# A change to a kernel

A Trainium2 kernel in raw Bass. Each change is traced through the code before it is run; then its result is given, and at the end why.

## The inputs

From the reference program:

~~~python
D_MODEL = 1024
BATCH = 1
SEQ = 256
DEPTH = 1
DEC_BATCH = 1
DEC_SEQ = 1024
PAST_LEN = 128
GRID_W = 64
NA_HEADS = 8
NA_HEAD_DIM = 64
NA_WIDTH = NA_HEADS * NA_HEAD_DIM
NA_KH_MAX = 8
NA_KW = 16
HG_HEADS = 4
HG_HEAD_DIM = 128
HG_WIDTH = HG_HEADS * HG_HEAD_DIM
HG_CHUNK = 64
N_EXPERTS = 16
EC_FACTOR = 2
D_FF = 2 * D_MODEL
IN_WIDTH = 3 * NA_WIDTH + 5 * HG_WIDTH + 2 * D_MODEL
ALPHA = (2 * DEPTH) ** 0.25
BETA = (8 * DEPTH) ** -0.25
LN_EPS = 1e-5
RMS_EPS = 1e-6
NEG_BIG = -1e30
F_MIN = 1e-30
kernel_name = 'hybrid_na_hgrn2_ec_encoder'
_drawn_inputs = setup_inputs
def setup_inputs(seed: int = 0) -> dict:
    key = jax.random.key(seed)
    ks = jax.random.split(key, 21)
    nrm = lambda k, shape, s: jax.random.normal(k, shape, jnp.float32) * s
    return {
        'x_prompt': nrm(ks[0], (BATCH, SEQ, D_MODEL), 1.0),
        'x_sample': nrm(ks[1], (DEC_BATCH, DEC_SEQ, D_MODEL), 1.0),
        'ln_in_g': 1.0 + nrm(ks[2], (D_MODEL,), 0.02),
        'ln_in_b': nrm(ks[3], (D_MODEL,), 0.02),
        'w_in': nrm(ks[4], (DEPTH, D_MODEL, IN_WIDTH), D_MODEL ** -0.5),
        'na_rpb': nrm(ks[5], (DEPTH, NA_HEADS, 2 * NA_KH_MAX - 1, 2 * NA_KW - 1), 0.1),
        'hg_lb_fwd': nrm(ks[6], (DEPTH, HG_WIDTH), 0.1),
        'hg_lb_bwd': nrm(ks[7], (DEPTH, HG_WIDTH), 0.1),
        'hg_norm_g': 1.0 + nrm(ks[8], (DEPTH, HG_WIDTH), 0.02),
        'w_branch_na': nrm(ks[9], (DEPTH, NA_WIDTH, D_MODEL), NA_WIDTH ** -0.5),
        'w_branch_hg': nrm(ks[10], (DEPTH, HG_WIDTH, D_MODEL), HG_WIDTH ** -0.5),
        'w_out': nrm(ks[11], (DEPTH, D_MODEL, D_MODEL), BETA * D_MODEL ** -0.5),
        'ln1_g': 1.0 + nrm(ks[12], (DEPTH, D_MODEL), 0.02),
        'ln1_b': nrm(ks[13], (DEPTH, D_MODEL), 0.02),
        'w_router': nrm(ks[14], (DEPTH, D_MODEL, N_EXPERTS), D_MODEL ** -0.5),
        'w_gate_e': nrm(ks[15], (DEPTH, N_EXPERTS, D_MODEL, D_FF), D_MODEL ** -0.5),
        'w_up_e': nrm(ks[16], (DEPTH, N_EXPERTS, D_MODEL, D_FF), D_MODEL ** -0.5),
        'w_down_e': nrm(ks[17], (DEPTH, N_EXPERTS, D_FF, D_MODEL), BETA * D_FF ** -0.5),
        'ln2_g': 1.0 + nrm(ks[18], (DEPTH, D_MODEL), 0.02),
        'ln2_b': nrm(ks[19], (DEPTH, D_MODEL), 0.02),
    }
def setup_inputs(seed=0):
    import zlib
    import numpy as np
    out = dict(_drawn_inputs(seed))
    spreads = {}
    factors = {'ln_in_b': 2.685,
     'na_rpb': 8.0,
     'hg_norm_g': 8.0,
     'ln1_g': 2.685,
     'ln2_g': 8.401,
     'ln2_b': 8.245,
     'ln1_b': 3.423}
    for name, (base, spread) in spreads.items():
        noise = np.random.default_rng([zlib.crc32(name.encode()), seed]).standard_normal(out[name].shape)
        drawn = base * np.exp(spread * noise) if base else spread * noise
        out[name] = __import__('jax').numpy.asarray(drawn.astype(out[name].dtype))
    for name, factor in factors.items():
        out[name] = (out[name] * factor).astype(out[name].dtype)
    return out
~~~

## The kernel

This version passes the check below. Parts that the changes do not touch are left out, as marked.

~~~python
import math
from contextlib import ExitStack
import concourse.bass as bass
from concourse import mybir
F32 = mybir.dt.float32
F32R = mybir.dt.float32r
I32 = mybir.dt.int32
U32 = mybir.dt.uint32
U8 = mybir.dt.uint8
ACT = mybir.ActivationFunctionType
ALU = mybir.AluOpType
AX = mybir.AxisListType
P = 128
D = 1024
KD = D // P
SEQS = ((0, 256), (256, 1024))
T = 1280
NT = T // P
# ... lines 19 to 23 left out
HGW = HG_HEADS * P
# ... lines 25 to 28 left out
NE = 16
CAPS = (2 * 256 // NE, 2 * 1024 // NE)
# ... lines 31 to 43 left out
        assert self.n in (0, self.per), (self.n, self.per)
# ... lines 45 to 48 left out
class Stage:
# ... lines 50 to 53 left out
    def sb(self, name, shape, dt=F32):
        return self.ctx.enter_context(self.nc.sbuf_tensor(f"{self.name}_{name}", shape, dt))
    def ps(self, name, shape, dt=F32):
        return self.ctx.enter_context(self.nc.psum_tensor(f"{self.name}_{name}", shape, dt))
# ... lines 58 to 110 left out
def stage_front(nc, ident, x, g, b, xln, w_in, h, hT, qk, xs, ws, xT_hi, xT_lo, room, carry,
                stored, bias_on_pool, load_pair):
    NB, XB = len(stored), 3
    units = []
# ... lines 115 to 128 left out
    assert ORDER[0] not in TURNED + HALVED and NT + 2 * LATE + 2 <= N and 2 * NT + 3 * (2 * NT - 1) < N
    with ExitStack() as ctx:
# ... lines 131 to 165 left out
        with nc.Block() as block:
            @block.sync
            def _(sp):
# ... lines 169 to 193 left out
                def store(i):
# ... lines 195 to 248 left out
            def _(pool):
                nc.gpsimd.memset(minus_half[:], -0.5).then_inc(half_made, 1)
                pool.wait_ge(half_made, 1)
                for t in range(NT):
# ... lines 253 to 256 left out
                    nc.gpsimd.tensor_scalar(veps[:, u:u + 1], mv[:, u, 1:2], LN_EPS, None, ALU.add).then_inc(var_eps, 1)
# ... lines 258 to 265 left out
            def _(pe):
                def turn(t):
                    pe.wait_ge(y_ready, t + 1)
                    if t >= 2:
                        pe.wait_ge(x_lo, t - 1)
                    for k in range(KD):
                        last = nc.tensor.transpose(tp[t % 2][:, k * P:(k + 1) * P], y[t % 2][:, k * P:(k + 1) * P],
                                                   ident[:])
                    last.then_inc(y_turned, 1)
# ... lines 275 to 365 left out
            def _(dve):
# ... lines 367 to 385 left out
                def gather_stats(t):
                    dve.wait_ge(measured, 2 * t + 2)
                    nc.vector.bn_aggr(mv[:, t % 2], stats[:, t % 2]).then_inc(var_ready, 1)
                def centre(t):
                    dve.wait_ge(var_ready, t + 1)
                    nc.vector.scalar_tensor_tensor(x_in[t % XB], x_in[t % XB], mv[:, t % 2, 0:1], g_all, ALU.subtract,
                                                   ALU.mult).then_inc(centred, 1)
                def shift(t):
                    dve.wait_ge(centred, t + 1)
                    dve.wait_ge(rstd_ready, t + 1)
                    if t >= 2:
                        dve.wait_ge(y_stored[t % 2], 16 * (t // 2))
                        dve.wait_ge(y_turned, t - 1)
                    nc.vector.scalar_tensor_tensor(y[t % 2], x_in[t % XB], rstd[:, t % 2:t % 2 + 1], b_all, ALU.mult,
                                                   ALU.add).then_inc(y_ready, 1)
# ... lines 401 to 457 left out
SLOTS = 5
# ... lines 459 to 543 left out
def stage_attention(nc, ident, h, qk, table, aT, pair, pair_in, h_stored, h_stores, stored, load_filler, load_first_head):
# ... lines 545 to 550 left out
    SLOTS, PSLOTS = 6, 4
# ... lines 552 to 555 left out
    with ExitStack() as ctx:
# ... lines 557 to 568 left out
        qk_done, biased, exp_done, inverted, normed = (s.sem(n) for n in ("qk_done", "biased", "exp", "inverted", "normed"))
# ... lines 570 to 582 left out
        with nc.Block() as block:
            @block.sync
            def _(sp):
# ... lines 586 to 595 left out
                def store(hp):
                    sp.wait_ge(o_copied, (hp + 1) * PAIRS)
                    sp.dma_start(aT[hp * P:(hp + 1) * P, :], out[:, hp % 2]).then_inc(stored[hp % 2], 16)
# ... lines 599 to 625 left out
            def _(pe):
# ... lines 627 to 641 left out
                def turn(g):
                    pe.wait_ge(normed, g + 1)
                    if g >= TBANKS:
                        pe.wait_ge(p_copied, g - TBANKS + 1)
                    for c in range(0, count_of(g), P):
                        last = nc.tensor.transpose(t_ps[g % TBANKS][:, c:c + P], sc[:, g % SLOTS, c:c + P], ident[:])
                    last.then_inc(p_turned, 1)
# ... lines 649 to 673 left out
            def _(dve):
                def bias(g):
# ... lines 676 to 685 left out
                    nc.vector.tensor_tensor_reduce(
                        as_keys(sc[:, n, 0:count], near), as_keys(s_ps[g % SBANKS][:, 0:count], near), table_of,
                        1.0, -NEG_BIG, ALU.add, ALU.min, nmax[:, n:n + 1]).then_inc(biased, 1)
                def invert(i):
                    dve.wait_ge(exp_done, 2 * i + 2)
                    both = slice(2 * i % SLOTS, 2 * i % SLOTS + 2)
                    nc.vector.reciprocal(inv[:, both], total[:, both]).then_inc(inverted, 1)
# ... lines 693 to 724 left out
            def _(act):
                def exp(g):
                    count, n = count_of(g), g % SLOTS
                    act.wait_ge(biased, g + 1)
                    nc.scalar.activation(sc[:, n, 0:count], sc[:, n, 0:count], ACT.Exp, bias=nmax[:, n:n + 1], scale=-1.0,
                                         accum_out=total[:, n:n + 1]).then_inc(exp_done, 1)
# ... lines 731 to 749 left out
def stage_recurrence(nc, ident, h, hT, xs, ws, lb, lb_in, o, room, carry, filling, o_stored,
# ... lines 751 to 757 left out
    WS, NR, NB = 3, 3, 3
# ... lines 759 to 766 left out
    with ExitStack() as ctx:
# ... lines 768 to 834 left out
        with nc.Block() as block:
# ... lines 836 to 1025 left out
            def _(act):
# ... lines 1027 to 1037 left out
                def gates(p, w):
# ... lines 1039 to 1043 left out
                    for d in range(2):
                        nc.scalar.activation(f[:, d], k[w][:, d], ACT.Sigmoid)
                        nc.scalar.activation(k[w][:, d], k[w][:, d], ACT.Sigmoid, scale=-1.0).then_inc(z_opened, 1)
                    act.wait_ge(q_in[w], 16 * (p // 2) + 16)
                    nc.scalar.activation(qT[w], qT[w], ACT.Silu).then_inc(q_done, 1)
                def scale_gates(p, w, d):
# ... lines 1050 to 1053 left out
                    nc.scalar.activation(f[:, d], f[:, d], ACT.Identity, bias=least, scale=one_less).then_inc(f_scaled, 1)
                    nc.scalar.activation(k[w][:, d], k[w][:, d], ACT.Copy, scale=one_less).then_inc(k_scaled, 1)
# ... lines 1056 to 1096 left out
                def head(hd, w):
# ... lines 1098 to 1113 left out
                    evict(units_until((hd, "added")))
# ... lines 1115 to 1127 left out
            def _(dve):
# ... lines 1129 to 1140 left out
                nc.vector.tensor_scalar(omlb[:], lb[:], -1.0, 1.0, ALU.mult, ALU.add).then_inc(chain, 1)
# ... lines 1142 to 1190 left out
                def states(hd):
                    dve.wait_ge(span_up, (hd + 1) * LEVELS)
                    steps = 0
                    for n, (d, a, count) in enumerate(ki_groups):
                        dve.wait_ge(ds_mm, hd * 2 * NG + n + 1)
                        order = list(range(a, a + count))
                        for c in order if d == 0 else reversed(order):
# ... lines 1198 to 1201 left out
                            add = ring[n % NR][:, (c - a) * P:(c - a + 1) * P]
                            if c in (starts, ends)[d]:
                                nc.vector.tensor_copy(S[:, d, to, :], add).then_inc(s_made, 1)
                            else:
                                nc.vector.scalar_tensor_tensor(S[:, d, to, :], S[:, d, c, :], span_rows(LEVELS)[:, d, c:c + 1],
                                                               add, ALU.mult, ALU.add).then_inc(s_made, 1)
# ... lines 1208 to 1220 left out
SAMPLE_ROWS, PROMPT_ROW = 32 + NE, 64
AFF_ROWS, AFF_COLS = PROMPT_ROW + NE, SEQS[1][1] // 2
def aff_place(t):
    at = t * P - SEQS[1][0]
    if at < 0:
# ... lines 1226 to 1233 stand in the diff
    lanes, cols = slice(0, row.shape[0]), slice(first_col + 8 * r, first_col + 8 * r + 8)
    if op == 0:
        return nc.vector.max(best[lanes, cols], row)
    if op == 1:
        return nc.vector.max_index(at[lanes, cols], best[lanes, cols], row)
    return nc.vector.match_replace(out=row, in_to_replace=best[lanes, cols], in_values=row, imm_value=-1.0)
def stage_mix_out(nc, ident, h, aT, o, norm_g, w_na, w_hg, w_out, xln, g, b, w_router, x1, y, affT, best, found_at,
# ... lines 1241 to 1247 left out
    with ExitStack() as ctx:
# ... lines 1249 to 1259 left out
        x_in, x1_sb = [room[:, 1], room[:, 2]], room[:, 3]
# ... lines 1261 to 1264 left out
        gg, oh = s.sb("gg", [P, HGW]), s.sb("oh", [P, HGW])
        mixt = s.sb("mixt", [P, D])
# ... lines 1267 to 1277 left out
        (w_hi_done, w_lo_done, norm_in, small_in, a_ready, o_ready, g_ready, sg_done, gg_half, gg_done, half_made,
         squared, ss_done, var_done, hstd_done, a_hi, a_lo, scaled, oh_done, oh_turned, o_hi, o_lo, open_done,
         acc_done, weighed, added, m_turned, m_hi_done, m_lo_done) = (s.sem(n) for n in (
             "w_hi_done", "w_lo_done", "norm_in", "small_in", "a_ready", "o_ready", "g_ready", "sg_done", "gg_half",
             "gg_done", "half_made", "squared", "ss_done", "var_done", "hstd_done", "a_hi", "a_lo", "scaled",
             "oh_done", "oh_turned", "o_hi", "o_lo", "open_done", "acc_done", "weighed", "added", "m_turned",
             "m_hi_done", "m_lo_done"))
        (out_done, summed, measured, var_ready, var_eps, rstd_ready, centred, x1_done, y_done, x1_turned, x1_copied,
         lg_done, maxed, exp_done, inverted, aff_done, aff_turned, aff_copied, x1_stored) = (s.sem(n) for n in (
             "out_done", "summed", "measured", "var_ready", "var_eps", "rstd_ready", "centred", "x1_done", "y_done",
             "x1_turned", "x1_copied", "lg_done", "maxed", "exp_done", "inverted", "aff_done", "aff_turned",
# ... lines 1289 to 1299 stand in the diff
        def wait_bank(eng, unit):
            n = place[unit] - 2
            if n < 0:
                return
            kind, t, half = units[n]
            if kind == "oh":
                eng.wait_ge(o_lo, t + 1)
            elif kind == "mix":
# ... lines 1308 to 1317 left out
        def half_of(x):
            return slice(x * 512, (x + 1) * 512)
# ... lines 1320 to 1327 left out
        def raw_block(n):
            if n < SLOTS:
                return room[:, n]
            if n < STAGED:
                return (mixt, g_all, b_all)[n - SLOTS][:]
# ... lines 1333 to 1338 left out
        with nc.Block() as block:
            @block.sync
            def _(sp):
# ... lines 1342 to 1359 left out
                def load_gates(t, x):
                    if t >= 1:
                        sp.wait_ge(added, 2 * t - 1 + x)
                    sp.dma_start(gates[:, x], h[rows(t), COL_GATE:COL_GATE + 2 * D]
                                 .rearrange("p (b n) -> p b n", b=2)[:, :, half_of(x)]).then_inc(gates_in[x], 16)
# ... lines 1365 to 1418 left out
            def _(pe):
                def turn(unit, src, done):
                    wait_bank(pe, unit)
                    for c in range(4):
                        last = nc.tensor.transpose(bank_of(unit)[:, c * P:(c + 1) * P], src[:, c * P:(c + 1) * P],
                                                   ident[:])
                    last.then_inc(done, 1)
                def mix(t, x, branches=(0, 1)):
                    for b in branches:
# ... lines 1428 to 1436 left out
                        for k in range(KB):
# ... lines 1438 to 1440 left out
                            nc.tensor.matmul(to[:], hi, wb_hi[:, b, k, half_of(x)], start=(k == 0), stop=False)
                            nc.tensor.matmul(to[:], hi, wb_lo[:, b, k, half_of(x)], start=False, stop=False)
                            last = nc.tensor.matmul(to[:], lo, wb_hi[:, b, k, half_of(x)], start=False,
                                                    stop=(k == KB - 1))
                        last.then_inc(acc_done, 1)
                def out(t, x):
                    if t >= 1:
                        pe.wait_ge(summed, 2 * t - 1 + x)
                    elif x == 0:
                        pe.wait_ge(f_copied, U)
                    for k in range(KD):
                        if x == 0 and k % 4 == 0:
# ... lines 1453 to 1460 stand in the diff
                        last = nc.tensor.matmul(acc_out[x][:], lo, wo_hi[:, k, half_of(x)], start=False,
                                                stop=(k == KD - 1))
                    last.then_inc(out_done, 1)
                def logits(t):
                    if t == 0:
# ... lines 1466 to 1474 left out
                def turn_aff(t):
                    pe.wait_ge(aff_done, t + 1)
                    nc.tensor.transpose(at, aff[:], ident[:]).then_inc(aff_turned, 1)
# ... lines 1478 to 1491 left out
                pe.wait_ge(oh_done, 1)
                turn(("oh", 0, 0), oh[:], oh_turned)
                fill(U - 1)
                for x in range(2):
                    mix(0, x, (0,))
                for x in range(2):
                    mix(0, x, (1,))
# ... lines 1499 to 1533 stand in the diff
                    act.wait_ge(fx_half, 2 * i + 2)
                    act.wait_ge(f_stored[i % 2], 16 * (i // 2))
                    nc.scalar.activation(fout[i % 2], acc_out[i % 2][:], ACT.Copy).then_inc(f_copied, 1)
                def weight_hi(n):
# ... lines 1538 to 1545 left out
                def open_heads(t):
                    act.wait_ge(g_ready, 16 * t + 16)
                    if t >= 1:
                        act.wait_ge(oh_done, t)
                    nc.scalar.activation(gg[:], g_in[:], ACT.Sigmoid).then_inc(sg_done, 1)
                def copy_a(t):
                    act.wait_ge(a_ready, 16 * t + 16)
                    if t >= 1:
                        act.wait_ge(acc_done, mixed_as(4 * t - 2) + 1)
                    nc.scalar.activation(act_hi[:, 0], a_in[:], ACT.Copy).then_inc(a_hi, 1)
# ... lines 1556 to 1563 stand in the diff
                    for n in range(2):
                        act.wait_ge(m_turned, 2 * t + n + 1)
                        nc.scalar.activation(m_hi[:, 4 * n:4 * n + 4], blocks(bank_of(("mix", t, n))[:]), ACT.Copy)\
                          .then_inc(m_hi_done, 1)
                def scale(t):
                    act.wait_ge(x1_done, t + 1)
                    nc.scalar.activation(x_in[t % 2], x1_sb, ACT.Copy, scale=ALPHA).then_inc(y_done, 1)
                def copy_x1(t):
                    for n in range(2):
                        act.wait_ge(x1_turned, 2 * t + n + 1)
                        if t >= 1:
                            act.wait_ge(lg_done, t)
                        nc.scalar.activation(x1T[:, 4 * n:4 * n + 4], blocks(bank_of(("x1", t, n))[:]), ACT.Copy)\
                          .then_inc(x1_copied, 1)
                def exp(t):
                    act.wait_ge(maxed, t + 1)
                    if t >= 1:
                        act.wait_ge(aff_turned, t)
                    if t == 0:
                        act.wait_ge(aff_cleared, 1)
                    nc.scalar.activation(aff[:, experts_of(t)], lg, ACT.Exp, bias=nmax[:], accum_out=total[:]).then_inc(exp_done, 1)
                for n in range(4):
                    weight_hi(n)
                open_heads(0)
                copy_a(0)
# ... lines 1589 to 1594 left out
                open_gates(0)
                open_heads(1)
                evict(U - 2)
                copy_oh(0)
                evict(U - 1)
                weight_hi(2 * KB)
                weight_hi(2 * KB + 1)
                copy_a(1)
                for n in range(2 * KB + 2, BLOCKS - 3):
                    weight_hi(n)
                copy_oh(1)
# ... lines 1606 to 1625 stand in the diff
                nc.gpsimd.memset(aff[:], 0.0).then_inc(aff_cleared, 1)
                nc.gpsimd.memset(affT[:], -1.0).then_inc(affT_cleared, 1)
                pool.wait_ge(half_made, 1)
                pool.wait_ge(norm_in, 16)
                def prepare(t):
# ... lines 1631 to 1635 left out
                    nc.gpsimd.tensor_scalar(ss[:], ss[:], 1.0 / P, RMS_EPS, ALU.mult, ALU.add).then_inc(var_done, 1)
# ... lines 1637 to 1640 left out
                def add(t, x):
                    pool.wait_ge(weighed, mixed_as(4 * t + 2 * x + 1) + 1)
                    if t >= 1:
                        pool.wait_ge(m_turned, 2 * t)
                    nc.gpsimd.tensor_tensor(mixt[:, half_of(x)], gates[:, x, 0], gates[:, x, 1], ALU.add)\
                      .then_inc(added, 1)
                def invert(t):
                    pool.wait_ge(var_ready, t + 1)
                    nc.gpsimd.tensor_scalar(veps[:], mv[:, 1:2], LN_EPS, None, ALU.add).then_inc(var_eps, 1)
                    pool.wait_ge(var_eps, t + 1)
                    nc.gpsimd.tensor_tensor(rstd[:], veps[:], mhalf[:, 0:1], ALU.pow).then_inc(rstd_ready, 1)
                def store(t):
                    pool.wait_ge(x1_done, t + 1)
                    pool.dma_start(x1[rows(t), :], x1_sb).then_inc(x1_stored, 16)
                    pool.wait_ge(y_done, t + 1)
# ... lines 1656 to 1674 stand in the diff
            @block.vector
            def _(dve):
                def weight_lo(n):
                    dve.wait_ge(w_hi_done, n + 1)
                    if n == 2 * KB:
# ... lines 1680 to 1682 left out
                def prepare(t):
                    dve.wait_ge(o_ready, 16 * t + 16)
                    if t >= 1:
                        dve.wait_ge(oh_turned, t)
                        dve.wait_ge(hstd_done, t)
                    nc.vector.tensor_tensor(oh[:], o_in[:], o_in[:], ALU.mult).then_inc(squared, 1)
                    dve.wait_ge(squared, t + 1)
                    nc.vector.tensor_reduce(ss[:], oh[:].rearrange("p (h c) -> p h c", c=P), AX.X, ALU.add)\
                      .then_inc(ss_done, 1)
                def a_low(t):
                    dve.wait_ge(a_hi, t + 1)
                    nc.vector.tensor_tensor(act_lo[:, 0], a_in[:], act_hi[:, 0].bitcast(F32), ALU.subtract)\
                      .then_inc(a_lo, 1)
                def norm_heads(t):
                    dve.wait_ge(hstd_done, t + 1)
                    dve.wait_ge(ss_done, t + 1)
                    nc.vector.tensor_tensor(oh[:].rearrange("p (h c) -> p h c", c=P),
# ... lines 1700 to 1704 left out
                    nc.vector.tensor_tensor(oh[:], oh[:], gg[:], ALU.mult).then_inc(oh_done, 1)
                def o_low(t):
                    dve.wait_ge(o_hi, t + 1)
                    nc.vector.tensor_tensor(act_lo[:, 1], blocks(bank_of(("oh", t, 0))[:]), act_hi[:, 1].bitcast(F32),
                                            ALU.subtract).then_inc(o_lo, 1)
                def weigh(t, x, b):
                    i = 4 * t + 2 * x + b
                    if b == 0:
                        dve.wait_ge(open_done, 2 * t + x + 1)
                    dve.wait_ge(acc_done, mixed_as(i) + 1)
                    nc.vector.tensor_tensor(gates[:, x, b], acc[i % MIX_BANKS][:], gates[:, x, b], ALU.mult)\
                      .then_inc(weighed, 1)
                def m_low(t):
                    for n in range(2):
                        dve.wait_ge(m_hi_done, 2 * t + n + 1)
                        nc.vector.tensor_tensor(m_lo[:, 4 * n:4 * n + 4], blocks(bank_of(("mix", t, n))[:]),
                                                m_hi[:, 4 * n:4 * n + 4].bitcast(F32), ALU.subtract)\
                          .then_inc(m_lo_done, 1)
                def add_up(t, x):
                    if x == 0:
                        dve.wait_ge(x_ready[t % 2], 16 * (t // 2) + 16)
                    dve.wait_ge(out_done, 2 * t + x + 1)
                    nc.vector.scalar_tensor_tensor(x_in[t % 2][:, half_of(x)], x_in[t % 2][:, half_of(x)], ALPHA,
                                                   acc_out[x][:], ALU.mult, ALU.add).then_inc(summed, 1)
                    dve.wait_ge(summed, 2 * t + x + 1)
                    nc.vector.bn_stats(stats[:, x, :], x_in[t % 2][:, half_of(x)]).then_inc(measured, 1)
                def gather_stats(t):
                    dve.wait_ge(measured, 2 * t + 2)
                    nc.vector.bn_aggr(mv[:], stats[:]).then_inc(var_ready, 1)
                def centre(t):
                    if t == 0:
                        dve.wait_ge(small_in, 48)
                    dve.wait_ge(var_ready, t + 1)
                    nc.vector.scalar_tensor_tensor(x_in[t % 2], x_in[t % 2], mv[:, 0:1], g_all[:], ALU.subtract,
                                                   ALU.mult).then_inc(centred, 1)
                def shift(t):
                    dve.wait_ge(centred, t + 1)
                    dve.wait_ge(rstd_ready, t + 1)
                    if t >= 1:
                        dve.wait_ge(x1_stored, 16 * t)
                        dve.wait_ge(y_done, t)
                        dve.wait_ge(x1_turned, 2 * t)
                    nc.vector.scalar_tensor_tensor(x1_sb, x_in[t % 2], rstd[:], b_all[:], ALU.mult, ALU.add)\
                      .then_inc(x1_done, 1)
                def find_max(t):
                    dve.wait_ge(lg_done, t + 1)
                    nc.vector.tensor_reduce(nmax[:], lg, AX.X, ALU.max, negate=True).then_inc(maxed, 1)
                def normalise(t):
                    dve.wait_ge(exp_done, t + 1)
                    nc.vector.reciprocal(inv[:], total[:]).then_inc(inverted, 1)
                    dve.wait_ge(inverted, t + 1)
                    nc.vector.tensor_scalar(aff[:, experts_of(t)], aff[:, experts_of(t)], inv[:], None, ALU.mult)\
                      .then_inc(aff_done, 1)
                def pick_sample(first, last):
                    for n in range(first, last):
                        if n == 0:
                            dve.wait_ge(aff_copied, SAMPLE_TILES)
                        else:
                            dve.wait_ge(picked, n)
                        pick(nc, n, affT[0:SAMPLE_ROWS, :], best, found_at, CAPS[0]).then_inc(picked, 1)
                def keep(t):
                    dve.wait_ge(aff_turned, t + 1)
                    col = aff_place(MIX_ORDER[t])[1]
                    if t == 0:
                        dve.wait_ge(affT_cleared, 1)
                    nc.vector.tensor_copy(affT[experts_of(t), col:col + P], at[experts_of(t), :]).then_inc(aff_copied, 1)
                for n in range(4):
                    weight_lo(n)
                a_low(0)
                prepare(0)
                for n in range(4, 8):
                    weight_lo(n)
                norm_heads(0)
                o_low(0)
                prepare(1)
                norm_heads(1)
                weigh(0, 0, 0)
                weigh(0, 1, 0)
                a_low(1)
                weight_lo(8)
                weigh(0, 0, 1)
                weight_lo(9)
                weight_lo(10)
                weigh(0, 1, 1)
                o_low(1)
                weight_lo(11)
                weigh(1, 0, 0)
                weight_lo(12)
                weigh(1, 0, 1)
# ... lines 1794 to 1858 stand in the diff
COLS = D // HALVES
STRIP = D // QUADS
PER = 2
KPARTS = KD // PER
INS, DOWNS = 2 * HALVES * KPARTS, NFT // PER
# ... lines 1864 to 1872 left out
def load_piece(sp, ring, w_ready, w_gate, w_up, w_down, g):
    e, n = divmod(g, PIECES)
    if n < INS:
        half, r = divmod(n, SESSION)
        kind, part = divmod(r, KPARTS)
        src, row, col = (w_gate, w_up)[kind], e * D + part * PER * P, half * D
# ... lines 1879 to 1882 left out
def stage_experts(nc, ident, x1, w_gate, w_up, w_down, affT, best, at, gates, picks, gates4, picks4, y, raw, low, between,
                  w_ready, norm_g, norm_b, out):
    CP, CS = CAPS
    G = NE * PIECES
    (_, n_prompt), (first_sample, n_sample) = SEQS
    assert AFF_COLS == n_sample // 2 and n_prompt <= AFF_COLS and EARLY_PICKS <= 3 * JOINT_ROUNDS[0]
    joint_cols = slice(CP + 8 * JOINT_ROUNDS[0], CP + 8 * JOINT_ROUNDS[0] + CP)
    prompt = slice(PROMPT_ROW, AFF_ROWS)
    PICKS = 3 * CS // 8 - 1
    with ExitStack() as ctx:
# ... lines 1893 to 1898 left out
        at_in = [s.sb(f"at_in{n}", [CAPS[n], 1], U32) for n in range(2)]
        at_out = [s.sb(f"at_out{n}", [CAPS[n], 1], U32) for n in range(2)]
        at_fix = [s.sb(f"at_fix{n}", [CAPS[n], 1], U32) for n in range(2)]
# ... lines 1902 to 1916 left out
        strip_ps, turn_ps = s.ps("strip", [P, 2, STRIP]), s.ps("turn", [P, COLS])
# ... lines 1918 to 1924 left out
        out_read, added, at_ready = (s.sem(n) for n in ("out_read", "added", "at_ready"))
# ... lines 1926 to 1954 left out
        with nc.Block() as block:
# ... lines 1956 to 1966 left out
            def _(pool):
# ... lines 1968 to 1973 left out
                def gather_first():
                    for n, (to, done) in enumerate(((rows_p, first_rows), (rows_s, gathered))):
                        pool.wait_ge(listed, n + 1)
                        pool.indirect_dma_start(to[:], None, x1, bass.IndirectOffsetOnAxis(at_in[n][:], 0)).then_inc(done, 16)
                    pool.wait_ge(made, 10)
                def gather(e):
# ... lines 1980 to 1982 left out
                    for n, to in enumerate((rows_p, rows_s)):
                        pool.indirect_dma_start(to[:], None, x1, bass.IndirectOffsetOnAxis(at_in[n][:], 0))\
                            .then_inc(gathered, 16)
                def scatter(e):
                    if e >= 1:
                        pool.wait_ge(added, 32 * e)
# ... lines 1989 to 1992 left out
                    pool.indirect_dma_start(y, bass.IndirectOffsetOnAxis(at_out[1][:], 0), out_s[:], None,
                                            compute_op=ALU.add).then_inc(added, 16)
                    pool.indirect_dma_start(y.rearrange("t (b c) -> (t b) c", c=STRIP), bass.IndirectOffsetOnAxis(at_out4[:], 0),
                                            out_p[:], None, compute_op=ALU.add).then_inc(added, 16)
# ... lines 1997 to 2008 left out
                def take_rstd(j):
                    u, lanes, _ = norm_rows(j)
                    pool.wait_ge(squared, j + 1)
                    nc.gpsimd.tensor_scalar(var[lanes, u:u + 1], square_sum[lanes, u:u + 1], 1.0 / D, LN_EPS, ALU.mult,
                                            ALU.add).then_inc(var_ready, 1)
# ... lines 2014 to 2029 left out
                def finish_rows():
                    pool.wait_ge(row_mv_ready, 2)
                    nc.gpsimd.tensor_scalar(row_var[:], row_mv[:, :, 1], LN_EPS, None, ALU.add).then_inc(row_var_ready, 1)
# ... lines 2033 to 2049 left out
                pool.wait_ge(added, 32 * FIRST)
# ... lines 2051 to 2054 left out
                for j in range(NT):
# ... lines 2056 to 2065 left out
                    if n == 8:
                        pool.wait_ge(added, 32 * (FIRST + 1))
# ... lines 2068 to 2079 left out
                pool.wait_ge(added, 32 * LAST)
# ... lines 2081 to 2100 left out
                pool.drain()
# ... lines 2102 to 2106 left out
            def _(pe):
# ... lines 2108 to 2149 left out
                def session(n):
# ... lines 2151 to 2159 left out
                    for m in range(SESSION):
# ... lines 2161 to 2164 left out
                        for k in range(PER):
                            if r < 2:
                                kind, kk = m // KPARTS, m % KPARTS * PER + k
                                x, start, stop = xT_p[:, kk, :], kk == 0, kk == KD - 1
                            else:
                                kind, f = 0, m * PER + k
# ... lines 2171 to 2176 left out
                def sample_half(g, x, k):
                    e, n = divmod(g, PIECES)
                    if n < INS:
                        half, r = divmod(n, SESSION)
                        kind, part = divmod(r, KPARTS)
# ... lines 2182 to 2373 left out
            def _(dve):
# ... lines 2375 to 2412 left out
                def add_rows(half, n, count):
# ... lines 2414 to 2421 left out
                    nc.vector.scalar_tensor_tensor(rows[:, cols], (gate_ps, down_ps)[n][half][lanes, :], gates[n][:, LAST:NE],
                                                   rows[:, cols], ALU.mult, ALU.add).then_inc(row_added, 1)
                    dve.wait_ge(row_added, count + 1)
                    nc.vector.bn_stats(row_stats[lanes, n, half, :], rows[:, cols]).then_inc(row_measured, 1)
                def gather_stats(n):
                    lanes = slice(0, CAPS[n])
                    dve.wait_ge(row_measured, 2 * n + 2)
                    nc.vector.bn_aggr(row_mv[lanes, n], row_stats[lanes, n]).then_inc(row_mv_ready, 1)
# ... lines 2430 to 2434 left out
                def scale_rows(n):
# ... lines 2436 to 2438 left out
                    nc.vector.scalar_tensor_tensor(rows[:], rows[:], row_rstd[lanes, n:n + 1], b_all[lanes], ALU.mult,
                                                   ALU.add).then_inc(row_done, 1)
                def weigh_prompt(e):
                    if e >= 1:
                        dve.wait_ge(added, 32 * e)
                    dve.wait_ge(prompt_mm, SESSIONS * e + SESSIONS)
                    nc.vector.tensor_scalar(out_p[:], strip_ps[:, 0, :], gates4[:, e:e + 1], None, ALU.mult).then_inc(out_read, 1)
                def weigh(e):
                    dve.wait_ge(sample_mm, PIECES * (e + 1))
                    for x in range(HALVES):
                        nc.vector.tensor_scalar(out_s[:, x * COLS:(x + 1) * COLS], down_ps[x][:], gates[1][:, e:e + 1], None,
                                                ALU.mult).then_inc(out_read, 1)
                def find_prompt():
                    nc.vector.tensor_copy(at_f[prompt, :], at[prompt, joint_cols]).then_inc(found, 1)
                    for j in range(QUADS):
                        nc.vector.tensor_scalar(at_4[prompt, j, :], at[prompt, joint_cols], float(D // STRIP), float(j),
                                                ALU.mult, ALU.add).then_inc(found, 1)
# ... lines 2456 to 2464 left out
                def list_sample():
                    dve.wait_ge(chosen, PICKS - EARLY_PICKS)
# ... lines 2467 to 2472 left out
                    nc.vector.tensor_scalar(pair[last_half, 1, :], at[last_half, back],
                                            float(first_sample + n_sample // 2), None, ALU.add).then_inc(paired, 1)
# ... lines 2475 to 2488 left out
                for n in range(EARLY_PICKS, PICKS):
                    r, op = divmod(n, 3)
                    if n > EARLY_PICKS:
                        dve.wait_ge(chosen, n - EARLY_PICKS)
# ... lines 2493 to 2545 left out
def build(nc, x, ln_in_g, ln_in_b, w_in, rpb, lb_fwd, lb_bwd, norm_g, w_na, w_hg, w_out, ln1_g, ln1_b, w_router,
# ... lines 2547 to 2550 left out
    x1, y = scratch("x1", [T, D]), scratch("y", [T, D])
# ... lines 2552 to 2555 left out
    with ExitStack() as ctx:
# ... lines 2557 to 2559 left out
        ctx.enter_context(nc.sbuf_tensor("side_pad", [P, 24], F32, side="right"))
        routing, mix = ctx.enter_context(ExitStack()), ctx.enter_context(ExitStack())
        with ExitStack() as bias:
            b = Stage(nc, bias, "bias")
            table = b.sb("table", [P, TABLE])
            with ExitStack() as under:
                under.enter_context(nc.sbuf_tensor("under_route", [P, 2 * TOK], F32, side="right"))
# ... lines 2567 to 2608 left out
            mix.enter_context(nc.sbuf_tensor("wroom_held", [P, SLOTS * D], F32, side="right"))
# ... lines 2610 to 2621 left out
        with ExitStack() as experts:
            m = Stage(nc, experts, "pieces")
            w_ready = m.sems("w_ready", RAW)
            with ExitStack() as shared:
                def piece(n):
                    return shared.enter_context(nc.sbuf_tensor(f"pieces_raw{n}", [P, PER * D], F32))
                shared.enter_context(nc.sbuf_tensor("pieces_head", [P, 16], F32))
                ring = [piece(n) for n in range(OVER_MIX)]
                shared.enter_context(nc.sbuf_tensor("pieces_gap", [P, GAP], F32))
# ... lines 2631 to 2669 left out
~~~

## The check

Each version is built for the chip and then run in the instruction-level simulator with its race detector on. The run must end, and the outputs must be finite and agree with the reference within bounds. A version can fail by a data race, a semaphore race, a deadlock, NaN or inf, wrong values, a read of memory that it has not written, or a refusal by the build. The simulator fills memory that was never written with NaN and refuses most reads of bytes that still belong to an earlier tile.

## Change 1, to the kernel above

~~~diff
--- before.py
+++ after.py
@@ -1226,8 +1226,8 @@
         return PROMPT_ROW, t * P
     return (32, at - AFF_COLS) if at >= AFF_COLS else (0, at)
 MIX_ORDER = [*range(SEQS[0][1] // P, NT), *range(SEQS[0][1] // P)]
-SAMPLE_TILES, EARLY_PICKS = SEQS[1][1] // P, 24
-JOINT_ROUNDS = range(8, 8 + CAPS[0] // 8)
+SAMPLE_TILES, EARLY_PICKS = SEQS[1][1] // P, 33
+JOINT_ROUNDS = range(11, 11 + CAPS[0] // 8)
 def pick(nc, n, row, best, at, first_col):
     r, op = divmod(n, 3)
     assert r not in JOINT_ROUNDS or row.shape[0] == AFF_ROWS
@@ -1289,11 +1289,17 @@
              "aff_copied", "x1_stored"))
         picked = s.sem("picked")
         y_stored, aff_cleared, affT_cleared = s.sems("y_stored", 2), s.sem("aff_cleared"), s.sem("affT_cleared")
+        Z = SAMPLE_TILES - 1
+        assert NT == Z + 3
         units = []
-        for t in range(-1, NT + 1):
-            units += [("oh", t + 1, 0)] if t + 1 < NT else []
-            units += [("mix", t, n) for n in range(2)] if 0 <= t < NT else []
-            units += [("x1", t - 1, n) for n in range(2)] if 0 <= t - 1 < NT else []
+        for t in range(-1, Z):
+            units += [("oh", t + 1, 0)]
+            units += [("mix", t, n) for n in range(2)] if 0 <= t else []
+            units += [("x1", t - 1, n) for n in range(2)] if 0 <= t - 1 else []
+        units += [("mix", Z, 0), ("mix", Z, 1), ("oh", Z + 1, 0)]
+        units += [("x1", t, n) for t in (Z - 1, Z) for n in range(2)]
+        units += [("oh", Z + 2, 0)]
+        units += [(kind, t, n) for kind in ("mix", "x1") for t in (Z + 1, Z + 2) for n in range(2)]
         place = {unit: n for n, unit in enumerate(units)}
         def bank_of(unit):
             return tp[place[unit] % 2]
@@ -1453,8 +1459,6 @@
                             pe.wait_ge(m_lo_done, 2 * t + k // 4 + 1)
                         if t == 0 and x == 0:
                             pe.wait_ge(w_lo_done, 2 * KB + k + 1)
-                        if t == SAMPLE_TILES and x == 0 and k == KD // 2:
-                            turn_aff(t - 1)
                         hi, lo = m_hi[:, k, :], m_lo[:, k, :]
                         nc.tensor.matmul(acc_out[x][:], hi, wo_hi[:, k, half_of(x)], start=(k == 0), stop=False)
                         nc.tensor.matmul(acc_out[x][:], hi, wo_lo[:, k, half_of(x)], start=False, stop=False)
@@ -1499,35 +1503,60 @@
                 pe.wait_ge(oh_done, 2)
                 turn(("oh", 1, 0), oh[:], oh_turned)
                 mix(1, 0)
-                for t in range(0, NT + 2):
-                    if 0 <= t - 2 < NT and t - 2 != SAMPLE_TILES - 1:
+                def turn_mix(t):
+                    for n in range(2):
+                        pe.wait_ge(added, 2 * t + n + 1)
+                        turn(("mix", t, n), mixt[:, half_of(n)], m_turned)
+                def turn_x1(t):
+                    pe.wait_ge(x1_done, t + 1)
+                    for n in range(2):
+                        turn(("x1", t, n), x1_sb[:, half_of(n)], x1_turned)
+                def turn_oh(t):
+                    pe.wait_ge(oh_done, t + 1)
+                    turn(("oh", t, 0), oh[:], oh_turned)
+                for t in range(0, Z):
+                    if t >= 2:
                         turn_aff(t - 2)
-                    if 1 <= t < NT - 1:
-                        pe.wait_ge(oh_done, t + 2)
-                        turn(("oh", t + 1, 0), oh[:], oh_turned)
+                    if t >= 1:
+                        turn_oh(t + 1)
                         mix(t + 1, 0)
-                    if 0 <= t < NT:
-                        for n in range(2):
-                            pe.wait_ge(added, 2 * t + n + 1)
-                            turn(("mix", t, n), mixt[:, half_of(n)], m_turned)
-                    if t + 1 < NT:
-                        mix(t + 1, 1)
-                    if t == NT - 1:
-                        out(t, 0)
-                    if 0 <= t - 1 < NT:
-                        pe.wait_ge(x1_done, t)
-                        for n in range(2):
-                            turn(("x1", t - 1, n), x1_sb[:, half_of(n)], x1_turned)
-                    if t == SAMPLE_TILES:
+                    turn_mix(t)
+                    mix(t + 1, 1)
+                    if t >= 1:
+                        turn_x1(t - 1)
+                    out(t, 0)
+                    if t >= 1:
                         logits(t - 1)
-                    if 0 <= t < NT - 1:
-                        out(t, 0)
-                    if t == NT - 1:
-                        out(t, 1)
-                    if 0 <= t - 1 < NT and t != SAMPLE_TILES:
-                        logits(t - 1)
-                    if 0 <= t < NT - 1:
-                        out(t, 1)
+                    out(t, 1)
+                turn_aff(Z - 2)
+                turn_mix(Z)
+                turn_oh(Z + 1)
+                mix(Z + 1, 0)
+                out(Z, 0)
+                turn_x1(Z - 1)
+                out(Z, 1)
+                logits(Z - 1)
+                mix(Z + 1, 1)
+                turn_aff(Z - 1)
+                turn_x1(Z)
+                turn_oh(Z + 2)
+                logits(Z)
+                mix(Z + 2, 0, (0,))
+                turn_aff(Z)
+                mix(Z + 2, 0, (1,))
+                turn_mix(Z + 1)
+                mix(Z + 2, 1)
+                out(Z + 1, 0)
+                out(Z + 1, 1)
+                turn_mix(Z + 2)
+                out(Z + 2, 0)
+                turn_x1(Z + 1)
+                out(Z + 2, 1)
+                logits(Z + 1)
+                turn_aff(Z + 1)
+                turn_x1(Z + 2)
+                logits(Z + 2)
+                turn_aff(Z + 2)
             @block.scalar
             def _(act):
                 def evict(i):
@@ -1556,8 +1585,8 @@
                 def copy_oh(t):
                     act.wait_ge(oh_turned, t + 1)
                     nc.scalar.activation(act_hi[:, 1], blocks(bank_of(("oh", t, 0))[:]), ACT.Copy).then_inc(o_hi, 1)
-                def open_gates(t):
-                    for x in range(2):
+                def open_gates(t, halves=(0, 1)):
+                    for x in halves:
                         act.wait_ge(gates_in[x], 16 * t + 16)
                         nc.scalar.activation(gates[:, x], gates[:, x], ACT.Sigmoid).then_inc(open_done, 1)
                 def copy_mix(t):
@@ -1606,20 +1635,38 @@
                 for n in range(BLOCKS - 3, BLOCKS):
                     weight_hi(n)
                 open_gates(1)
-                for t in range(0, NT + 1):
-                    if 1 <= t < NT - 1:
+                for t in range(0, Z):
+                    if t >= 1:
                         copy_oh(t + 1)
                         open_gates(t + 1)
-                    if t < NT:
-                        copy_mix(t)
-                    if 0 <= t - 1:
+                    copy_mix(t)
+                    if t >= 1:
                         scale(t - 1)
-                    if t + 2 < NT:
-                        open_heads(t + 2)
-                        copy_a(t + 2)
-                    if 0 <= t - 1:
+                    open_heads(t + 2)
+                    copy_a(t + 2)
+                    if t >= 1:
                         copy_x1(t - 1)
                         exp(t - 1)
+                copy_mix(Z)
+                copy_oh(Z + 1)
+                open_gates(Z + 1)
+                open_heads(Z + 2)
+                scale(Z - 1)
+                copy_x1(Z - 1)
+                exp(Z - 1)
+                copy_a(Z + 2)
+                copy_x1(Z)
+                copy_oh(Z + 2)
+                open_gates(Z + 2, (0,))
+                exp(Z)
+                open_gates(Z + 2, (1,))
+                scale(Z)
+                for t in (Z + 1, Z + 2):
+                    copy_mix(t)
+                for t in (Z + 1, Z + 2):
+                    scale(t)
+                    copy_x1(t)
+                    exp(t)
             @block.gpsimd
             def _(pool):
                 nc.gpsimd.memset(mhalf[:], -0.5).then_inc(half_made, 1)
@@ -1656,19 +1703,28 @@
                     pool.dma_start(y[rows(t), :], x_in[t % 2]).then_inc(y_stored[t % 2], 16)
                 prepare(0)
                 prepare(1)
-                for t in range(-1, NT + 1):
-                    if 0 <= t - 1:
+                for t in range(-1, Z):
+                    if t >= 1:
                         invert(t - 1)
-                    if t + 1 < NT:
-                        add(t + 1, 0)
-                    if 0 <= t - 1:
+                    add(t + 1, 0)
+                    if t >= 1:
                         store(t - 1)
-                    if t == NT - 1:
-                        pool.drain()
-                    if 0 <= t < NT - 2:
+                    if t >= 0:
                         prepare(t + 2)
-                    if t + 1 < NT:
-                        add(t + 1, 1)
+                    add(t + 1, 1)
+                invert(Z - 1)
+                add(Z + 1, 0)
+                store(Z - 1)
+                prepare(Z + 2)
+                invert(Z)
+                store(Z)
+                add(Z + 1, 1)
+                add(Z + 2, 0)
+                add(Z + 2, 1)
+                pool.drain()
+                for t in (Z + 1, Z + 2):
+                    invert(t)
+                    store(t)
                 pool.wait_ge(x1_stored, 16 * NT)
                 for u in range(2):
                     pool.wait_ge(y_stored[u], 16 * (NT // 2))
@@ -1794,65 +1850,86 @@
                 m_low(0)
                 for n in range(13, BLOCKS):
                     weight_lo(n)
-                for t in range(0, NT - 1):
-                    if 0 <= t - 1 < NT:
+                for t in range(0, Z):
+                    if t >= 1:
                         add_up(t - 1, 1)
-                    if 1 <= t < NT - 1:
                         o_low(t + 1)
-                    if 0 <= t - 1 < NT:
                         gather_stats(t - 1)
-                    if 1 <= t < NT - 1:
                         weigh(t + 1, 0, 0)
-                    if 0 <= t - 1 < NT:
                         centre(t - 1)
-                    if 1 <= t < NT - 1:
                         weigh(t + 1, 0, 1)
-                    if 0 <= t - 1 < NT:
                         shift(t - 1)
-                    if 1 <= t < NT:
                         m_low(t)
-                    if 0 <= t - 2 < NT:
+                    if t >= 2:
                         keep(t - 2)
-                    if t + 1 < NT:
-                        weigh(t + 1, 1, 0)
-                    if t + 2 < NT:
-                        prepare(t + 2)
-                    if t + 1 < NT:
-                        weigh(t + 1, 1, 1)
-                    if t + 2 < NT:
-                        a_low(t + 2)
-                        norm_heads(t + 2)
-                    if t < SAMPLE_TILES:
-                        add_up(t, 0)
-                    if 0 <= t - 1 < NT:
+                    weigh(t + 1, 1, 0)
+                    prepare(t + 2)
+                    weigh(t + 1, 1, 1)
+                    a_low(t + 2)
+                    norm_heads(t + 2)
+                    add_up(t, 0)
+                    if t >= 1:
                         find_max(t - 1)
                         normalise(t - 1)
-                t = NT - 1
-                keep(t - 2)
-                pick_sample(0, 3)
-                add_up(t - 1, 0)
-                pick_sample(3, 8)
-                add_up(t - 1, 1)
-                gather_stats(t - 1)
-                m_low(t)
-                centre(t - 1)
-                shift(t - 1)
-                pick_sample(8, 11)
-                add_up(t, 0)
-                pick_sample(11, 15)
-                add_up(t, 1)
-                gather_stats(t)
-                centre(t)
-                find_max(t - 1)
-                shift(t)
-                normalise(t - 1)
-                keep(t - 1)
-                pick_sample(15, 21)
-                find_max(t)
-                pick_sample(21, 22)
-                normalise(t)
-                pick_sample(22, EARLY_PICKS)
-                keep(t)
+                add_up(Z - 1, 1)
+                gather_stats(Z - 1)
+                m_low(Z)
+                o_low(Z + 1)
+                centre(Z - 1)
+                keep(Z - 2)
+                shift(Z - 1)
+                weigh(Z + 1, 0, 0)
+                weigh(Z + 1, 0, 1)
+                prepare(Z + 2)
+                add_up(Z, 0)
+                norm_heads(Z + 2)
+                add_up(Z, 1)
+                gather_stats(Z)
+                find_max(Z - 1)
+                centre(Z)
+                normalise(Z - 1)
+                shift(Z)
+                weigh(Z + 1, 1, 0)
+                weigh(Z + 1, 1, 1)
+                a_low(Z + 2)
+                keep(Z - 1)
+                o_low(Z + 2)
+                find_max(Z)
+                normalise(Z)
+                keep(Z)
+                pick_sample(0, 1)
+                weigh(Z + 2, 0, 0)
+                pick_sample(1, 2)
+                weigh(Z + 2, 0, 1)
+                m_low(Z + 1)
+                pick_sample(2, 5)
+                weigh(Z + 2, 1, 0)
+                pick_sample(5, 8)
+                weigh(Z + 2, 1, 1)
+                pick_sample(8, 12)
+                add_up(Z + 1, 0)
+                pick_sample(12, 18)
+                add_up(Z + 1, 1)
+                gather_stats(Z + 1)
+                centre(Z + 1)
+                m_low(Z + 2)
+                shift(Z + 1)
+                pick_sample(18, 23)
+                add_up(Z + 2, 0)
+                pick_sample(23, 28)
+                find_max(Z + 1)
+                add_up(Z + 2, 1)
+                gather_stats(Z + 2)
+                centre(Z + 2)
+                normalise(Z + 1)
+                shift(Z + 2)
+                keep(Z + 1)
+                pick_sample(28, 31)
+                find_max(Z + 2)
+                pick_sample(31, 32)
+                normalise(Z + 2)
+                pick_sample(32, EARLY_PICKS)
+                keep(Z + 2)
                 dve.wait_ge(picked, EARLY_PICKS)
 RAW, HI = 12, 4
 QUADS, HALVES = 4, 2
~~~

### Trace

1. The diff, hunk by hunk.
 - Constants: `EARLY_PICKS` goes from 24 to 33, and `JOINT_ROUNDS` from 8..11 to 11..14. This touches columns of `best` and `found_at`.
 - `units`: with `Z = SAMPLE_TILES - 1`, a new order of turned blocks over the two `tp` banks.
 - `out`: the `turn_aff` inside the group goes.
 - PE: the loop runs t = 0..6, then a written-out tail for tiles 7, 8, 9.
 - ACT: `open_gates` takes `halves`; the loop runs t = 0..6, then a written-out tail.
 - Pool: the loop runs t = -1..6, then a tail; `pool.drain()` moves.
 - DVE: the loop runs t = 0..6, then a tail with 33 picks interleaved.
 - No buffer, shape or semaphore is added.

2. Constants. `SAMPLE_TILES` = 1024/128 = 8, so Z = 7, and NT = 10 = Z + 3: the new assert holds. CAPS = (32, 128). `EARLY_PICKS <= 3 * JOINT_ROUNDS[0]` is 33 <= 33. `joint_cols` = 120..151, and the last round, r = 15, ends at 32 + 128 = 160, as it did before. Early picks reach r = 10, outside `JOINT_ROUNDS`, so the assert in `pick` holds. PICKS = 47, so the joint rounds (n = 33..44) fit. Four joint rounds of 8 give the prompt its 32. This hunk closes.

3. Do `units` and the PE turns agree? For t = -1..6 the list is oh t+1, mix t, x1 t-1. PE turns oh 0, oh 1, mix 0, then at t = 1 oh 2, mix 1, x1 0, and at t = 6 oh 7, mix 6, x1 5. The tail list is mix 7 (two), oh 8, x1 6, x1 7, oh 9, mix 8, mix 9, x1 8, x1 9. The PE tail calls `turn_mix(Z)`, `turn_oh(Z + 1)`, `turn_x1(Z - 1)`, `turn_x1(Z)`, `turn_oh(Z + 2)`, `turn_mix(Z + 1)`, `turn_mix(Z + 2)`, `turn_x1(Z + 1)`, `turn_x1(Z + 2)`. The two agree, so bank parity and `wait_bank` refer to the right predecessors.

4. Order of accumulations. PE issues mix(7,1) at t = 6, then mix(8,0), mix(8,1), mix(9,0) as branch 0 then branch 1, then mix(9,1). Each branch is its own group (`start=(k == 0)`), so `turn_aff(Z)` between branches splits no group. DVE weighs tile 8 as (0,0), (0,1), (1,0), (1,1), then tile 9 likewise, which is rising order. The body of `mixed_as` is left out; the issue order of these tiles is still the plain one.

5. Routing chain. PE has turn_aff(t-1) before logits(t) throughout: aff 5, logits 6, aff 6, logits 7, aff 7, logits 8, aff 8, logits 9, aff 9. DVE has keep(t-1) before normalise(t): keep 5, normalise 6, keep 6, normalise 7, keep 7, normalise 8, keep 8, normalise 9, keep 9. exp(t) waits `aff_turned` for t, which PE issues before logits(t). The first pick waits `aff_copied` at 8, and keep(7) stands just before it. Later keeps write rows 64..79, outside `affT[0:SAMPLE_ROWS]`, which is 0..47. This closes.

6. ACT tail beside the Pool tail. The ACT order is copy_mix(7), copy_oh(8), open_gates(8), open_heads(9), scale(6), copy_x1(6), exp(6), copy_a(9), copy_x1(7), copy_oh(9), open_gates(9,(0,)), exp(7), open_gates(9,(1,)), scale(7). The Pool order is invert(6), add(8,0), store(6), prepare(9), invert(7), store(7), add(8,1), add(9,0), add(9,1). Each stream blocks at an unmet wait, so everything behind the wait stays unissued.

7. Can ACT pass open_gates(8)? It needs `gates_in[1]` at 144, from load_gates(8,1), whose wait is `added` >= 2*8 - 1 + 1 = 16. The Pool loop t = -1..6 adds tiles 0..7, sixteen increments. It passes. open_heads(9) now stands ahead of scale(6), and needs the load of g for tile 9. Where SP issues that load relative to the x load of tile 8 is in omitted lines, so this point stays open.

8. Can ACT pass open_gates(9,(0,))? load_gates(9,0) waits `added` >= 17. add(8,0) is the 17th, and it stands before store(6). It passes.

9. Can ACT pass open_gates(9,(1,))? The line is `act.wait_ge(gates_in[x], 16 * t + 16)`, with t = 9 and x = 1: 160. Each load_gates(t,1) gives 16, so the tenth is required: load_gates(9,1). SP holds it with `sp.wait_ge(added, 2 * t - 1 + x)` = 18. The 18th increment of `added` is add(8,1): sixteen in the loop, add(8,0) makes 17, add(8,1) makes 18.

10. What stands before add(8,1) on Pool? `invert(Z)`, then `store(Z)`. store(7) runs `pool.wait_ge(x1_done, t + 1)` = 8, starts the x1 DMA, then `pool.wait_ge(y_done, t + 1)` = 8. `y_done` is incremented only by `scale`, once a tile; the eighth increment is scale(7). The tail order on ACT is `open_gates(Z + 2, (1,))` and only then `scale(Z)`.

11. The cycle is therefore: ACT at open_gates(9,(1,)) waits for SP's load_gates(9,1); SP waits for `added` 18; Pool's add(8,1) sits behind store(7); store(7) waits for `y_done` 8; scale(7) sits behind open_gates(9,(1,)) on ACT. Could another increment release one link? `gates_in[1]` at 160 needs all ten loads of half 1, `added` comes only from `add`, and `y_done` only from `scale` on the printed lines. No link has slack, and timing does not matter. The Trainium skill's hang page names an unsatisfiable set of semaphore waits as a usual cause of a kernel hang.

12. Was this cycle in the earlier order? There ACT ran open_gates(9) and then scale(7) at t = 8, but Pool had add(8,1) at the end of its t = 7 pass, before store(7) at t = 8. Moving store(7) ahead of add(8,1) closes the loop. The split of `open_gates` relieves half 0 only.

13. Remaining places, briefly. DVE find_max(8), add_up(9,1), gather_stats(9), centre(9), normalise(8), shift(9): `mv` is reused after invert(8) has read it, because shift(8) waits `rstd_ready` 9 before gather_stats(9). Likewise gather_stats(7) follows shift(6). The moved `pool.drain()` takes no wait with it.

14. Weighing. Constants, turned-block order, accumulation order and the routing chain close. The SP order in step 7 stays open. The cycle of steps 9 to 11 rests wholly on printed lines and is met on every schedule, in the tail around tile 7. The forecast is that the run stops with ACT, SP and Pool waiting on one another.

Verdict before the run: it deadlocks (chance of passing: 4 in 100).

### Result

The version deadlocked.

~~~text
DeadlockException: Deadlock detected!
simulate(): machine quiescent with 17 timeline(s) still parked — deadlock:
  core 0 I-10951: parked on SemWait { wait: SyncWait { sync_type: semaphore, id: 175, ant_name: Some("mo_added"), wait_mode: sem_ge_imm, wait_value: Some(18), wait_reg: None }, receive_overhead_ns: 12 }
  core 0 I-11431: parked on SemWait { wait: SyncWait { sync_type: semaphore, id: 147, ant_name: Some("mo_gates_in1"), wait_mode: sem_ge_imm, wait_value: Some(160), wait_reg: None }, receive_overhead_ns: 8 }
  core 0 I-11672: parked on SemWait { wait: SyncWait { sync_type: semaphore, id: 187, ant_name: Some("mo_y_done"), wait_mode: sem_ge_imm, wait_value: Some(8), wait_reg: None }, receive_overhead_ns: 8 }
  core 0 I-12242: parked on SemWait { wait: SyncWait { sync_type: semaphore, id: 177, ant_name: Some("mo_m_hi_done"), wait_mode: sem_ge_imm, wait_value: Some(17), wait_reg: None }, receive_overhead_ns: 7 }
[cut]
~~~

## Trying a fix

Step 11 found this cycle. The printed part of the cut message shows its waits: `mo_gates_in1` 160, `mo_added` 18, `mo_y_done` 8; `mo_m_hi_done` 17 is a follower. `scale(Z)` must precede `open_gates(Z + 2, (1,))`; `copy_x1(Z)` already implies its input, and Pool's order can stay.

~~~diff
--- before.py
+++ after.py
@@ -1660,6 +1660,6 @@
                 open_gates(Z + 2, (0,))
                 exp(Z)
+                scale(Z)
                 open_gates(Z + 2, (1,))
-                scale(Z)
                 for t in (Z + 1, Z + 2):
                     copy_mix(t)
~~~

The run already reached the wait for 160, so `exp(Z)` is passed, and `x1_done` 8 has been met. `scale(Z)` can then release `store(Z)`, `add(Z + 1, 1)`, the last half load and the gate in turn. The swapped calls touch different tiles and each semaphore keeps its count. On the printed lines the tails of tiles 8 and 9 close without another cycle. What remains is a fault hidden so far, such as a race in the later tail or in omitted waits. Chance of passing: 84 in 100.

The patched version passed the check.

The run confirms that the reordered ACT tail ends the deadlock and that the outputs pass; the patched version was not run on a chip. The patch cures the fault. It keeps the change's interleaving and Pool's order, and drops only the order that put the second gate half of tile 9 before scale(7). Issuing `add(Z + 1, 1)` before `store(Z)` on Pool would also break the cycle on the printed lines.

## Why change 1 failed

The deciding rule comes from the code: each engine issues its stream in order, and a wait for at least a count holds everything behind it until the semaphore has reached that count.

Before the change, Pool issued add(8,1) at the end of its t = 7 pass and store(7) only at t = 8, so that add did not depend on scale(7); it stood behind store(6) and so needed only scale(6).

The skill's hang page lists unsatisfiable waits as a cause of hangs, so a chip would hang too (not run).

The trace in hindsight. Steps 9 to 11 decided it, and the message carries their values. The message does not name the engine of the wait for `mo_added` 18: besides `load_gates(9,1)` on SP, `turn_mix(Z + 1)` on PE waits for the same count. The link through SP rests on the printed wait in `load_gates` and on `mo_gates_in1` never reaching 160; the lines that call `load_gates` are left out. Step 12 correctly found what protected the earlier order.

Step 7 left open whether ACT passes open_heads(9), since the SP order is in omitted lines. The first result settles it: ACT parked later, at the second gate half. Step 8 is borne out in the same way.

Step 4 rested partly on the omitted body of `mixed_as`. The failing run stopped before it could settle tile 9's second half; the patched version ran through that half and passed. The trace named no second fault, and the patched version showed none.

To carry over. When calls change places in in-order engine streams, compute the value of each wait that now stands ahead of other work and follow it through every engine, the DMA-issuing queue included, to see whether the increment it needs now stands behind that same wait.
